# A change to a kernel

A Trainium2 kernel in raw Bass. Each change is traced through the code before it is run; then its result is given, and at the end why.

## The inputs

From the reference program:

~~~python
D_MODEL = 1024
BATCH = 1
SEQ = 512
DEPTH = 2
DEC_BATCH = 8
DEC_SEQ = 4
PAST_LEN = 2048
PAGE_SIZE = 128
MIX_WIDTH = D_MODEL
HEAD_DIM = 64
GLA_HEADS = 4
GLA_DV = (MIX_WIDTH // 2) // GLA_HEADS
GLA_DK = GLA_DV // 2
GLA_QK_W = GLA_HEADS * GLA_DK
GLA_V_W = GLA_HEADS * GLA_DV
GATE_RANK = 16
GATE_NORM = 16.0
GLA_CHUNK = 64
SWA_HEADS = (MIX_WIDTH - GLA_V_W) // HEAD_DIM
SWA_KV_HEADS = 2
SWA_GROUP = SWA_HEADS // SWA_KV_HEADS
SWA_Q_W = SWA_HEADS * HEAD_DIM
SWA_KV_W = SWA_KV_HEADS * HEAD_DIM
WINDOW = 128
ROT_DIM = HEAD_DIM // 4
ROPE_THETA = 500000.0
D_FF = 2816
EPS = 1e-6
IN_SPLITS = (GLA_QK_W, GLA_QK_W, GLA_V_W, GLA_V_W, GATE_RANK, SWA_Q_W, SWA_KV_W, SWA_KV_W)
IN_WIDTH = 2 * GLA_QK_W + 2 * GLA_V_W + GATE_RANK + SWA_Q_W + 2 * SWA_KV_W
kernel_name = 'hymba_gla_swa_macaron_step'
_drawn_inputs = setup_inputs
def setup_inputs(seed: int = 0) -> dict:
    key = jax.random.key(seed)
    ks = jax.random.split(key, 24)
    f32 = jnp.float32
    win_buf = min(WINDOW, PAST_LEN)
    def nrm(k, shape, scale):
        return jax.random.normal(k, shape, f32) * scale
    def gain(k, shape):
        return 1.0 + 0.02 * jax.random.normal(k, shape, f32)
    return {
        'x_prompt': nrm(ks[0], (BATCH, SEQ, D_MODEL), 1.0),
        'x_sample': nrm(ks[1], (DEC_BATCH, DEC_SEQ, D_MODEL), 1.0),
        'state_gla': nrm(ks[2], (DEPTH, DEC_BATCH, GLA_HEADS, GLA_DK, GLA_DV), 0.5),
        'cache_swa_k': nrm(ks[3], (DEPTH, DEC_BATCH, win_buf, SWA_KV_HEADS, HEAD_DIM), 1.0),
        'cache_swa_v': nrm(ks[4], (DEPTH, DEC_BATCH, win_buf, SWA_KV_HEADS, HEAD_DIM), 1.0),
        'norm_ffn1': gain(ks[5], (DEPTH, D_MODEL)),
        'w_ffn1_gu': nrm(ks[6], (DEPTH, D_MODEL, 2 * D_FF), D_MODEL ** -0.5),
        'w_ffn1_down': nrm(ks[7], (DEPTH, D_FF, D_MODEL), D_FF ** -0.5),
        'norm_mix': gain(ks[8], (DEPTH, D_MODEL)),
        'w_in': nrm(ks[9], (DEPTH, D_MODEL, IN_WIDTH), D_MODEL ** -0.5),
        'w_gate_up': nrm(ks[10], (DEPTH, GATE_RANK, GLA_QK_W), GATE_RANK ** -0.5),
        'b_gate': nrm(ks[11], (DEPTH, GLA_QK_W), 0.1),
        'gla_norm': gain(ks[12], (DEPTH, GLA_V_W)),
        'attn_sinks': nrm(ks[13], (DEPTH, SWA_HEADS), 0.5),
        'swa_norm': gain(ks[14], (DEPTH, SWA_Q_W)),
        'w_out': nrm(ks[15], (DEPTH, MIX_WIDTH, D_MODEL), MIX_WIDTH ** -0.5),
        'norm_ffn2': gain(ks[16], (DEPTH, D_MODEL)),
        'w_ffn2_gu': nrm(ks[17], (DEPTH, D_MODEL, 2 * D_FF), D_MODEL ** -0.5),
        'w_ffn2_down': nrm(ks[18], (DEPTH, D_FF, D_MODEL), D_FF ** -0.5),
        'norm_final': gain(ks[19], (D_MODEL,)),
    }
def setup_inputs(seed=0):
    import zlib
    import numpy as np
    out = dict(_drawn_inputs(seed))
    spreads = {}
    factors = {'norm_ffn1': 3.562,
     'gla_norm': 20.95,
     'attn_sinks': 4.601,
     'swa_norm': 12.931,
     'norm_ffn2': 6.334,
     'norm_final': 7.98}
    for name, (base, spread) in spreads.items():
        noise = np.random.default_rng([zlib.crc32(name.encode()), seed]).standard_normal(out[name].shape)
        drawn = base * np.exp(spread * noise) if base else spread * noise
        out[name] = __import__('jax').numpy.asarray(drawn.astype(out[name].dtype))
    for name, factor in factors.items():
        out[name] = (out[name] * factor).astype(out[name].dtype)
    return out
~~~

## The kernel

This version passes the check below. Parts that the changes do not touch are left out, as marked.

~~~python
from contextlib import ExitStack
import numpy as np
import concourse.bass as bass
from concourse import mybir
F32 = mybir.dt.float32
F32R = mybir.dt.float32r
I32 = mybir.dt.int32
ALU = mybir.AluOpType
ACT = mybir.ActivationFunctionType
AX_X = mybir.AxisListType.X
P = 128
D = 1024
DEPTH = 2
SEQ = 512
NB = 8
NT = 4
SAMP = NB * NT
T = SEQ + SAMP
TH = T // 2
KT = D // P
D_FF = 2816
FT = D_FF // P
WIN = 128
HD = 64
PAST = 2048
# ... lines 26 to 29 left out
GH = 4
# ... lines 31 to 33 left out
RING = 4
# ... lines 35 to 42 left out
NPAIR = 4
PHASE = FT // 2
N1 = PHASE - PLAIN
ND = KT // 2
GU2 = N1 + ND
NU = GU2 + PHASE + ND
NGU = N1 + PHASE
NPL = 2 * PLAIN
KH = KT // 2
WB = KH * P
PB = PLAIN * P
PL_GU = 2 * PLAIN
PL_MIX = PL_GU
PL_H1 = PL_MIX + CH_MIX
PL_LAYER = PL_H1 + PL_GU
assert PL_LAYER % RING == 0 and PL_H1 % RAW == 0 and PL_GU % RAW == 0 and PHASE == PLAIN + 2 * NPAIR and NU % 2
OPS = ["A11", "S1", "S2", "A12", "S4", "S3", "A22"]
SUMS = ["S1", "S3", "S2", "S4"]
POOL_LOW = ["A11", "A12", "S4", "S3", "A22"]
RHS = ["B11", "B21", "B22", "T2", "T3", "T4", "T1"]
PRODUCTS = {"A11": ("B11", 0, True), "S1": ("T1", 2, True), "S2": ("T2", 1, True), "A12": ("B21", 0, False),
            "S4": ("B22", 2, False), "S3": ("T3", 1, False), "A22": ("T4", 0, True)}
SETS = [PRODUCTS[op][0] for op in OPS]
B_ORDER = ["n11", "n12", "n13", "n14", "T1", "n21", "n22", "n23", "n24", "T2", "T3", "T4"]
SLAB = {"B11": 0, "B12": 1, "T1": 2, "B21": 3, "B22": 4, "T3": 5, "T2": 0, "T4": 1}
GU_PAIR = [2, 0, 1, 0, 1, 2]
HIGH_ORDER = ["B11", "T1", "B21", "B22", "T2", "T3", "T4"]
DVE_SETS = ["B11", "T2", "T3", "T4"]
POOL_SETS = ["T1", "B21", "B22"]
PIECES = [(0, P), (P, P), (TH, P), (TH + P, P), (2 * P, TH - 2 * P), (TH + 2 * P, TH - 2 * P)]
JOBS = ["kS", "vS", "qS0", "qS1", "qS2", "qS3", "a", "kG0", "z0", "kG1", "z1", "qG0", "qG1",
        "vG0", "vG1", "vG2", "vG3", "rG0", "rG1", "rG2", "squares", "rG3"] + [f"out{n}" for n in range(KT)]
UNITS = [(b, jj) for jj in range(2) for b in range(NBLK)]
def in_chunk(name):
    c = 0
    for n in IN_TILES:
        if n == name:
            return c
        c += 2 if n == "a" else 1
    raise KeyError(name)
def job_pair(i):
    return 2 if i == 0 else 0 if i == 2 else i % 2
def is_down(s):
    return N1 <= s < GU2 or s >= GU2 + PHASE
def tile_of(s):
    return PLAIN + s if s < N1 else PHASE + s - GU2
def place_of(f):
    g = f % PHASE
    if g < PLAIN:
        return "plain", g
    return ("left", "right")[(g - PLAIN) % 2], (g - PLAIN) // 2
def mixer_steps():
    n = len(UNITS)
    slot = {1: [("rope", 0)],
            2: [("vstr", 0), ("rope", 1), ("scan", 0)],
            3: [("rope", 2)],
            4: [("rope", 3)],
            6: [("rope", 4)],
            7: [("samp_q", 0)],
            10: [("gatef", 0), ("gatef", 1)],
            11: [("gate", 0)],
            12: [("decay", 0)],
# ... lines 105 to 124 stand in the diff
        steps.append(("in", i))
        if i == 0:
            steps.append(("norm", 0))
        if name != "squares":
            steps.append(("evac", i))
        mine = slot.get(i, [])
        if i in unit_slots:
            u = unit_slots.index(i)
            steps += [("pv", u - 2)] * (0 <= u - 2 < n)
            steps += [x for x in mine if x[0] == "vtr"]
            steps += [("score", u)] * (0 <= u < n)
            steps += [("ptr", u - 1)] * (0 <= u - 1 < n)
            steps += [x for x in mine if x[0] in ("rope", "samp_q", "gate", "decay", "keys")]
            steps += [("nrm", u)] * (0 <= u < n)
            mine = [x for x in mine if x not in steps]
        steps += mine
    return steps
def trunk(nc, xT, stream, gains, lparams, wa2, cos_t, sin_t, swa_mask, samp_mask, gla_mask,
          glas_mask, bmask, ident_d, s0_d, kc_d, vc_d, y_d, s_p_d, kv_p_d, s_s_d, k_s_d, v_s_d):
    U = T * 4
    base = -(-nc.sbuf_base // 64) * 64
    plan = {"at": base}
    def sb(name, shape, dt=F32, at=None):
        size = int(np.prod(shape[1:])) * 4
        if at is None:
            at = plan["at"]
            plan["at"] += -(-size // 64) * 64
        return nc.alloc_sbuf_tensor_at(name, list(shape), dt, offset=at)
    ctx = ExitStack()
    with ctx:
        big = plan["at"]
        plan["at"] += 4 * 7 * 2 * TH * 4 + FT * 2 * U
        rhs = [sb("rhs0", [P, KH, 2, 7, TH], F32R, at=big + 34 * U), sb("rhs1", [P, KH, 2, 7, TH], F32R, at=big)]
        act_c = [sb("act_c0", [P, NPAIR, 2, 7, TH], F32R, at=big),
                 sb("act_c1", [P, NPAIR, 2, 7, TH], F32R, at=big + 34 * U)]
        act_p = sb("act_p", [P, PLAIN, 2, T], F32R, at=big + 28 * U)
        h_end = sb("h_end", [P, 2, KT, T], F32R, at=big)
        h_mid = sb("h_mid", [P, 2, KT, T], F32R, at=big + 46 * U)
        hs = [h_end, h_mid]
        b_tmp = [sb("b_tmp0", [P, 6, KH, TH], at=big + 16 * U), sb("b_tmp1", [P, 6, KH, TH], at=big + 34 * U)]
        s_tmp0 = sb("s_tmp00", [P, 2, WB], at=big + 62 * U)
        pl_hi = [sb(f"pl_hi{i}", [P, PB], F32R, at=big + 62 * U + i * PB * 4) for i in range(2)]
        t2_buf = sb("t2_buf", [P, TH], at=big + 62 * U + 2 * PB * 4)
        d_tmp = [sb("d_tmp0", [P, 4, TH], at=big + 34 * U), sb("d_tmp1", [P, 4, TH], at=big + 16 * U)]
        d_sq = [sb("d_sq0", [P, 2, T], at=big + 42 * U), sb("d_sq1", [P, 2, T], at=big + 18 * U)]
        x = sb("x", [P, KT, T], at=big + 64 * U)
        arena = big + 2 * U
        s_ring = sb("s_ring", [P, 4, 2, P], at=big)
        sq_buf = sb("sq_buf", [P, 2, T], at=big + 62 * U)
        w_raw = sb("w_raw", [P, RAW, KT * P])
        w_hi = sb("w_hi", [P, RING, KT * P], F32R)
        w_lo = sb("w_lo", [P, RING, KT * P], F32R)
        s_tmp = []
        for half in range(2):
            last = (2 * ((half * PL_H1 + PL_GU) % RING) + len(OPS)) % (2 * RING) * WB * 4
            s_tmp.append([sb(f"s_tmp{half}{i}", [P, WB], at=plan["at"] - (2 - i) * RING * KT * P * 4 + last)
                          for i in range(2)])
        pl_raw = sb("pl_raw", [P, PB], at=plan["at"])
        rs = sb("rs", [P, T])
        pl_lo = [sb("pl_lo0", [P, PB], F32R, at=plan["at"])]
        g_buf = sb("g_buf", [P, 2, T])
        pl_lo.append(sb("pl_lo1", [P, PB], F32R, at=plan["at"]))
# ... lines 187 to 194 left out
        rt = sb("rt", [P, 5 * GH])
# ... lines 196 to 252 left out
        ps = ctx.enter_context(nc.psum_tensor("ps", [P, 8, 512], F32))
        def pair(i):
            return ps[:, 2 * i:2 * i + 2, 0:TH]
        def halves(ap):
            return ap.rearrange("p (h n) -> p h n", h=2)
        def operand(ring, j, half):
            at = (2 * ((half * PL_H1 + PL_GU) % RING) + j) % (2 * RING)
# ... lines 260 to 273 left out
        def banks(s, first, count, step=1):
# ... lines 275 to 302 left out
        def go_out():
# ... lines 304 to 311 left out
        lo_ready = sem("lo_ready")
# ... lines 313 to 375 left out
        m_names = ["loaded", "s0_loaded", "in_done", "in_used", "v_step", "a_step",
# ... lines 377 to 380 left out
                   "att_done", "att_out", "kv_done", "state_made", "o_done", "o_out", "ga_done",
                   "ga_out", "go_done", "go_out", "klm_made", "gkv_done", "gkv_used", "r_silu",
                   "gsq", "gss_done", "g_root", "g_recip", "gbc_done", "ssq", "s_added", "ssum_done", "s_root", "q_paired",
# ... lines 384 to 389 left out
        def earlier(pos, step):
            return sum(x[0] == step for x in STEPS[:pos])
# ... lines 392 to 414 left out
        def _(sp):
            def whole(l, p, c):
                n = l * PL_LAYER + p
                if n >= RAW:
                    sp.wait_ge(lo_ready, n + 1 - RAW)
# ... lines 420 to 430 left out
            def unit_blocks(l, half, s):
                n = unit(l, half, s)
                if s == 0:
                    ch = l * PL_LAYER + half * PL_H1 + PL_GU
                    sp.wait_ge(lo_ready, ch - 1)
                    block(l, half, s, "A11")
                    block(l, half, s, "A12")
                    sp.wait_ge(lo_ready, ch)
# ... lines 439 to 478 left out
            for l in range(DEPTH):
                ffn_half(l, 0)
                for q in range(2, CH_MIX):
                    whole(l, PL_MIX + q, CH_FFN + q)
# ... lines 483 to 489 left out
        def _(pool):
            pool.memset(ones[:, :], 1.0).then_inc(ones_set, 1)
            def low(l, p):
                pool.wait_ge(hi_ready, l * PL_LAYER + p + 1)
                pool.tensor_tensor(w_lo[:, p % RING, :], w_raw[:, p % RAW, :], w_hi[:, p % RING, :].bitcast(F32),
                                   ALU.subtract).then_inc(lo_ready, 1)
# ... lines 496 to 560 left out
            for l in range(DEPTH):
                for p in range(0 if l == 0 else RING, PL_GU):
                    low(l, p)
                units(l, 0)
                low(l, PL_MIX)
                plain_low(l, 0, NU - 1, 1)
                add_square(l, 0, KT - 3)
                low(l, PL_MIX + 1)
                add_square(l, 0, KT - 2)
                low(l, PL_MIX + 2)
                low(l, PL_MIX + 3)
                add_square(l, 0, KT - 1)
                for p in range(PL_MIX + RING, PL_H1):
# ... lines 574 to 578 left out
                for p in range(PL_H1 + RING, PL_LAYER):
# ... lines 580 to 593 left out
        def _(pe):
            def product(dst, slot, col, rhs_hi, rhs_lo, first, last):
                cols = slice(col, col + P)
                for w, r in ((w_hi, rhs_hi), (w_lo, rhs_hi), (w_hi, rhs_lo)):
                    for hf in range(2):
                        ins = pe.matmul(dst[:, hf, :], w[:, slot, cols], r[:, hf * TH:(hf + 1) * TH],
                                        start=first and w is w_hi and r is rhs_hi,
                                        stop=last and r is rhs_lo)
                return ins
            def model_tile(dst, chunk, slot, h, stage=None, middle=None):
                pe.wait_ge(lo_ready, chunk + 1)
                for k in range(KT):
# ... lines 606 to 609 left out
                    ins = product(dst, slot, k * P, h[:, 0, k, :], h[:, 1, k, :], k == 0, k == KT - 1)
# ... lines 611 to 690 left out
                        pe.wait_ge(copied, n + 1)
                    elif op == "S4":
                        pe.wait_ge(w_made, n + 1)
                    elif op == "S3":
                        pe.wait_ge(v_made, n + 1)
                    elif op == "A22" and s >= GU2 + PHASE and not is_final(l, half):
                        pe.wait_ge(part_low, part_count(l, half, 2 * (s - GU2 - PHASE), 0))
                    elif op == "A22" and is_down(s):
                        pe.wait_ge(x_out, 4 * d + 1)
                    elif op == "A22":
                        pe.wait_ge(top_silu, gu_before(l, half, s) + 1)
                    if first_down(s) and op in OPS[0:3]:
                        act_wait(l, half, s, op, NPAIR - 1)
                        unit_product(half, s, op, range(NPAIR - 1, NPAIR)).then_inc(prod_done, 1)
                        continue
                    operand_ready(n, op)
                    banks_free(l, half, s, op)
                    if first_down(s):
                        act_wait(l, half, s, op, NPAIR - 1)
                    unit_product(half, s, op).then_inc(prod_done, 1)
                    if is_down(s) and op == "A12":
                        pe.wait_ge(pl_low, 2 * d + 1)
                        plain_product(s, 0, 0, 0)
                    elif is_down(s) and op == "S4":
                        plain_product(s, 0, 2, 1)
                    elif is_down(s) and op == "A22":
                        pe.wait_ge(pl_low, 2 * d + 2)
                        plain_product(s, 1, 0, 0)
                        pe.wait_ge(u3_made, n + 1)
                        plain_product(s, 1, 1, 1)
            def ffn_half(l, half):
                ch = l * PL_LAYER + half * PL_H1
                fb = plains(l, half, 0)
                gb = (2 * l + half) * PLAIN
                stage = l * 3 + half * 2
                pe.wait_ge(*h_tile(stage, 4))
                for q in range(PL_GU):
                    if q == 3:
                        pe.wait_ge(act_ready, fb + 1)
                    elif q == 4:
                        pe.wait_ge(gate_scaled, gb + 2)
                    model_tile(pair(GU_PAIR[q]), ch + q, (half * PL_H1 + q) % RING, hs[half],
                               stage if q == 0 else None, stage if q == 1 else None).then_inc(chunk_done, 1)
                    if q == 0:
                        norm_sum(stage)
                for s in range(NU):
                    window(l, half, s)
            def output_half(ch, half, n, dst):
                c = CH_IN + half * 4 + n // 2
                pe.wait_ge(lo_ready, ch + (c + 1))
                slot = (PL_MIX + c) % RING
                for k in range(4):
                    if n == 0:
                        pe.wait_ge(m["mix_ready"], half * 4 + k + 1)
                    ins = product(dst, slot, (n % 2 * 4 + k) * P, *mixed(half * 4 + k),
                                  k == 0, k == 3)
                ins.then_inc(chunk_done if n % 2 else m["in_done"], 1)
            def square_sum(dst, squares):
                for hf in range(2):
                    ins = pe.matmul(dst[:, hf, :], ones[:, :], squares[:, hf * TH:(hf + 1) * TH],
                                    start=True, stop=True)
                return ins
# ... lines 753 to 760 stand in the diff
                        if i >= 3:
                            pe.wait_ge(m["in_used"], i - 1)
                        dst = pair(job_pair(i))
                        if name == "squares":
                            pe.wait_ge(m["s_added"], 1)
                            ins = square_sum(dst, sq_tile(0))
                            ins.then_inc(m["ssum_done"], 1)
                            continue
                        if name[:3] == "out":
                            output_half(ch, 0, int(name[3]), dst)
                            continue
                        if name[0] == "z":
                            pr = int(name[1])
                            pe.wait_ge(m["loaded"], 16 * N_LOADS)
                            pe.wait_ge(m["in_used"], JOBS.index("a") + 1)
                            for hf in range(2):
                                ins = pe.matmul(dst[:, hf, :], wa[0:16, pr * P:(pr + 1) * P],
                                                aT[0:16, hf * TH:(hf + 1) * TH], start=True, stop=True)
# ... lines 779 to 785 stand in the diff
                                    ins = product(dst, (PL_MIX + c + part) % RING, (k % 4) * P, h_mid[:, 0, k, :],
                                                  h_mid[:, 1, k, :], k == 0, k == KT - 1)
                                if part == 0:
                                    ins.then_inc(chunk_done, 1)
                        else:
                            ins = model_tile(dst, ch + c, (PL_MIX + c) % RING, h_mid,
                                             stage if i == 0 else None, stage if i == 1 else None)
                        ins.then_inc(chunk_done, 1)
                    elif step == "norm":
                        norm_sum(stage)
                    elif step == "vstr":
                        pe.wait_ge(m["in_used"], 2)
                        pe.wait_ge(rs_copied, l * 3 + 2)
                        for tb in range(5):
                            w = P if tb < 4 else SAMP
                            dst = ps[0:w, 6, tb * P:(tb + 1) * P] if tb < 4 else ps[0:w, 7, 0:P]
                            ins = pe.transpose(dst, vS[:, tb * P:tb * P + w], ident[:, :])
                        ins.then_inc(m["vst_done"], 1)
                    elif step == "score":
                        b, jj = UNITS[i]
                        pe.wait_ge(m["roped"], 2 * jj + 3)
                        if i >= 1:
                            pe.wait_ge(m["masked"], i)
                        k0 = max(b - 1, 0) * WIN
                        o = 0 if b else WIN
                        for g in range(2):
                            rows = slice(g * HD, (g + 1) * HD)
                            for uu in range(2):
                                ins = pe.matmul(ps[:, 4 + g, uu * 256 + o:(uu + 1) * 256],
                                                qS[rows, 2 * jj + uu, b * WIN:(b + 1) * WIN],
                                                kS[rows, k0:(b + 1) * WIN], start=True, stop=True)
                        ins.then_inc(m["score_done"], 1)
                    elif step == "ptr":
                        b, jj = UNITS[i]
                        pe.wait_ge(m["normed"], i + 1)
                        if i >= 1:
                            pe.wait_ge(m["attn_out"], i)
                        else:
                            pe.wait_ge(m["vst_out"], 2)
                        if earlier(pos, "vtr"):
                            pe.wait_ge(m["v_out"], earlier(pos, "vtr"))
                        for a in range(4):
                            for kb in range(0 if b else 1, 2):
                                o = (a % 2) * 256 + kb * WIN
                                ins = pe.transpose(ps[:, 6 + a // 2, o:o + WIN],
                                                   s_tile(i)[:, a * 256 + kb * WIN:a * 256 + (kb + 1) * WIN],
                                                   ident[:, :])
                        ins.then_inc(m["ptr_done"], 1)
                    elif step == "pv":
                        b, jj = UNITS[i]
                        pe.wait_ge(m["pt_out"], i + 1)
                        for a in range(4):
                            g, uu = divmod(a, 2)
                            for kb in range(0 if b else 1, 2):
                                o = a * 256 + kb * WIN
                                ins = pe.matmul(ps[g * HD:(g + 1) * HD, 6, uu * WIN:(uu + 1) * WIN],
                                                vs_tok[:, b - 1 + kb, g * HD:(g + 1) * HD], p_t[:, o:o + WIN],
                                                start=kb == (0 if b else 1), stop=kb == 1)
                        ins.then_inc(m["pv_done"], 1)
                    elif step == "samp_s":
                        pe.wait_ge(m["loaded"], 16 * N_LOADS)
                        pe.wait_ge(m["masked"], len(UNITS))
                        pe.wait_ge(m["q_set"], 1)
# ... lines 849 to 866 left out
                    elif step == "samp_o":
                        pe.wait_ge(m["st_out"], 2)
                        pe.wait_ge(m["v_out"], earlier(pos, "vtr"))
# ... lines 870 to 877 left out
                    elif step == "kltr":
# ... lines 879 to 890 left out
                    elif step == "vtr":
                        if i < 3:
                            pe.wait_ge(m["pt_out"], earlier(pos, "ptr"))
# ... lines 894 to 899 left out
                        if i < 4:
                            pe.wait_ge(m["in_used"], JOBS.index(f"vG{i}") + 1)
# ... lines 902 to 904 left out
                        else:
                            for h in range(GH):
# ... lines 907 to 909 left out
                    elif step == "kv":
                        pe.wait_ge(m["att_out"], i // 2 + 1)
                        rows = slice((i % 2) * CHUNK, (i % 2 + 1) * CHUNK)
                        for h in range(GH):
                            pr, hh = divmod(h, 2)
                            ins = pe.matmul(ps[hh * HD:(hh + 1) * HD, 4 + i % 2, pr * P:(pr + 1) * P],
                                            klT[rows, i // 2, h * HD:(h + 1) * HD],
                                            v_tok[rows, i // 2, h * P:(h + 1) * P], start=True, stop=True)
                        ins.then_inc(m["kv_done"], 1)
                    elif step == "att":
                        if i == 0:
                            pe.wait_ge(m["ga_out"], 1)
                        else:
                            pe.wait_ge(m["state_made"], 2 * i)
                        for h in range(GH):
                            pr, hh = divmod(h, 2)
                            rows = slice(hh * HD, (hh + 1) * HD)
                            ins = pe.matmul(ps[:, 4 + hh, pr * P:(pr + 1) * P], kG[rows, pr, i * P:(i + 1) * P],
                                            qG[rows, pr, i * P:(i + 1) * P], start=True, stop=True)
                        ins.then_inc(m["att_done"], 1)
                    elif step == "o":
                        pe.wait_ge(m["att_out"], i + 1)
                        pe.wait_ge(m["state_made"], 2 * i + 1)
                        if i == 0:
                            pe.wait_ge(m["go_out"], 1)
                        else:
                            pe.wait_ge(m["o_out"], i)
                        if earlier(pos, "gs_kv"):
                            pe.wait_ge(m["gkv_used"], earlier(pos, "gs_kv"))
                        for h in range(GH):
                            pr, hh = divmod(h, 2)
                            at, bank = pr * P, 6 + hh
                            pe.matmul(ps[:, bank, at:at + P], v_tok[:, i, h * P:(h + 1) * P],
                                      attm[:, i % 2, hh, pr, :], start=True, stop=False)
                            for c in (2 * i, 2 * i + 1):
                                if c == 0:
                                    continue
                                o = at + (c % 2) * CHUNK
                                ins = pe.matmul(ps[:, bank, o:o + CHUNK],
                                                s_ring[hh * HD:(hh + 1) * HD, c % 4, pr, :],
                                                qG[hh * HD:(hh + 1) * HD, pr, c * CHUNK:(c + 1) * CHUNK],
                                                start=False, stop=c == 2 * i + 1)
                        ins.then_inc(m["o_done"], 1)
                    elif step == "gs_att":
                        pe.wait_ge(m["kb_made"], 2)
                        pe.wait_ge(m["kl_out"], 3)
                        for h in range(GH):
                            pr, hh = divmod(h, 2)
                            rows = slice(hh * HD, (hh + 1) * HD)
                            ins = pe.matmul(ps[0:SAMP, 4 + hh, pr * SAMP:(pr + 1) * SAMP], kG[rows, pr, SEQ:T],
                                            qG[rows, pr, SEQ:T], start=True, stop=True)
                        ins.then_inc(m["ga_done"], 1)
                    elif step == "gs_o":
                        pe.wait_ge(m["ga_out"], 1)
                        pe.wait_ge(m["s0_loaded"], 16)
                        pe.wait_ge(m["v_out"], 5)
                        pe.wait_ge(m["q_paired"], 1)
                        for h in range(GH):
                            pr, hh = divmod(h, 2)
                            pe.matmul(go_out()[:, pr, :, hh, :], v_tok[0:SAMP, 4, h * P:(h + 1) * P],
                                      atts[0:SAMP, hh, pr, :].rearrange("p (b t) -> p b t", t=NT),
                                      start=h == 0, stop=False)
                        for pr in range(2):
                            for b in range(NB):
                                ins = pe.matmul(go_out()[:, pr, b, :, :], s0[:, b, pr, :], qd[:, pr, b, :, :],
                                                start=False, stop=pr == 1 and b == NB - 1)
                        ins.then_inc(m["go_done"], 1)
                    elif step == "gs_kv":
                        pe.wait_ge(m["klm_made"], i + 1)
                        pe.wait_ge(m["o_out"], earlier(pos, "o"))
                        if i >= 2:
                            pe.wait_ge(m["gkv_used"], i - 1)
                        for h in range(GH):
                            pr, hh = divmod(h, 2)
                            ins = pe.matmul(ps[hh * HD:(hh + 1) * HD, 6 + i % 2, pr * P:(pr + 1) * P],
                                            klm[0:SAMP, i % 2, h * HD:(h + 1) * HD],
                                            v_tok[0:SAMP, 4, h * P:(h + 1) * P], start=True, stop=True)
                        ins.then_inc(m["gkv_done"], 1)
                    elif step == "gss":
                        pe.wait_ge(m["gsq"], GH)
                        pe.wait_ge(m["att_out"], NBLK)
                        pe.wait_ge(m["state_made"], NCHK)
                        for h in range(GH):
                            for tb in range(5):
                                w = P if tb < 4 else SAMP
                                c = h * 4 + tb if tb < 4 else 16 + h
                                ins = pe.matmul(ps[0:w, 4, c:c + 1], sq_tile(h)[:, tb * P:tb * P + w],
                                                ones[:, 0:1], start=True, stop=True)
                        ins.then_inc(m["gss_done"], 1)
                    elif step == "gbc":
                        pe.wait_ge(m["g_recip"], 2)
                        if i == 1:
                            pe.wait_ge(m["gkv_used"], NB)
                            pe.wait_ge(m["o_out"], NBLK)
                        elif i >= 2:
                            pe.wait_ge(m["mix_made"], 4 + i - 1)
                        for tb in range(5):
                            w, c = (P, 4 * i + tb) if tb < 4 else (SAMP, 16 + i)
                            ins = pe.matmul(ps[:, 4 + 2 * (i % 2) + tb // 4, (tb % 4) * P:(tb % 4) * P + w],
                                            rt[0:w, c:c + 1].to_broadcast([w, P]), ident[0:w, 0:w],
                                            start=True, stop=True)
                        ins.then_inc(m["gbc_done"], 1)
                pe.wait_ge(m["gkv_used"], NB)
                for n in range(KT):
                    if n == 2:
                        pe.wait_ge(m["in_used"], len(JOBS))
                    if n >= 4:
                        pe.wait_ge(*h_tile(l * 3 + 2, n - 4))
                    output_half(ch, 1, n, pair((n + 2) % 4))
            pe.wait_ge(ones_set, 1)
            pe.wait_ge(start_loaded, 32)
            for l in range(DEPTH):
                ffn_half(l, 0)
                mixer(l)
                ffn_half(l, 1)
            norm_sum(DEPTH * 3)
            norm_spread(DEPTH * 3)
        @block.scalar
        def _(act):
            def high_part(l, p, freed=None):
                act.wait_ge(raw_loaded[p % RAW], l * (PL_LAYER // RAW * 16) + (p // RAW + 1) * 16)
                if freed is None:
                    act.wait_ge(chunk_done, l * PL_LAYER + p + 1 - RING)
                else:
                    act.wait_ge(prod_done, freed)
                act.activation(w_hi[:, p % RING, :], w_raw[:, p % RAW, :], ACT.Copy).then_inc(hi_ready, 1)
            def square(l, n):
                act.wait_ge(x_ready, x_count(l, n))
                act.activation(h_mid[:, 0, n, :], pair((n + 2) % 4), ACT.Copy,
                               scale=lp[:, LG + KT + n:LG + KT + n + 1])
                if n >= 3:
                    act.wait_ge(sq_added, (l * 3 + 1) * (KT - 2) + n - 2)
                dst = ssum[:, :] if n == 0 else sq_buf[:, n % 2, :]
                act.activation(halves(dst), pair((n + 2) % 4), ACT.Square).then_inc(sq_made, 1)
                act.activation(halves(x[:, n, :]), pair((n + 2) % 4), ACT.Copy).then_inc(x_kept, 1)
            def out_part(l, half, s, i):
# ... lines 1046 to 1055 left out
                dst = ssum[:, part] if n == 0 else d_sq[half][:, n % 2, part]
                act.activation(dst, src, ACT.Square).then_inc(part_sq, 1)
# ... lines 1058 to 1065 left out
            def rs_copy(phase):
                act.wait_ge(rs_spread, phase + 1)
                act.activation(halves(rs[:, :]), pair(3), ACT.Copy).then_inc(rs_copied, 1)
            def unit_high(l, half, s, op):
# ... lines 1070 to 1073 left out
                else:
                    act.wait_ge(chunk_done, l * PL_LAYER + half * PL_H1 + PL_GU - RING + j // 2 + 1)
# ... lines 1076 to 1130 left out
            def plain_act(l, half, f):
                act_part(l, half, f, pair(GU_PAIR[2 * f + 1]))
# ... lines 1133 to 1137 left out
            def window(l, half, s):
                n, last = unit(l, half, s), s == NU - 1
                kind = "down" if s and is_down(s - 1) else place_of(tile_of(s - 1))[0] if s else "plain"
                chunk = l * PL_LAYER + (PL_LAYER if half else PL_MIX)
# ... lines 1142 to 1226 left out
            def mixer(l):
                c0 = PL_MIX
# ... lines 1229 to 1233 left out
                for pos, (step, i) in enumerate(STEPS):
# ... lines 1235 to 1245 left out
                    elif step == "in":
                        name = JOBS[i]
                        if name[:3] == "out":
                            n = int(name[3])
                            if n % 2:
                                high_part(l, c0 + CH_IN + n // 2 + RING)
                        elif name[0] != "z" and name != "squares":
                            if i == 0:
                                root(l * 3 + 1)
                            for part in range(2 if name == "a" else 1):
                                c = in_chunk(name) + part
                                high_part(l, c0 + c + RING)
# ... lines 1258 to 1290 left out
                    elif step == "gatef":
                        z = (t1, shuf)[i]
                        act.wait_ge(m["in_used"], JOBS.index(f"z{i}") + 1)
# ... lines 1294 to 1305 left out
                    elif step == "vtr":
# ... lines 1307 to 1314 left out
                    elif step == "kltr":
# ... lines 1316 to 1330 left out
                    elif step == "silu":
                        act.wait_ge(m["in_used"], JOBS.index(f"rG{i}") + 1)
                        act.activation(rG[:, i, :], rG[:, i, :], ACT.Silu).then_inc(m["r_silu"], 1)
                    elif step == "ssq":
                        act.wait_ge(m["so_out"], 1)
                        act.activation(sq_tile(i), qS[:, i, :], ACT.Square).then_inc(m["ssq"], 1)
                    elif step == "s_norm":
                        act.wait_ge(m["ssum_done"], 1)
                        act.activation(halves(sq_tile(0)), pair(job_pair(JOBS.index("squares"))), ACT.Sqrt,
                                       bias=eps[:, :], scale=1.0 / (4 * P)).then_inc(m["s_root"], 1)
                    elif step == "gss":
# ... lines 1342 to 1346 left out
                    elif step in ("smix", "gmix"):
                        k = i + (4 if step == "gmix" else 0)
                        act.wait_ge(m["mix_made"], k + 1)
                        src = qS[:, i, :] if step == "smix" else a_buf[:, i % 2, :]
                        act.activation(mixed(k)[0], src, ACT.Copy).then_inc(m["mix_high"], 1)
                    elif step == "o":
# ... lines 1353 to 1358 left out
                        ins.then_inc(m["o_out"], 1)
                    elif step == "gs_o":
                        act.wait_ge(m["go_done"], 1)
                        for hh in range(2):
                            ins = act.activation(oG[:, hh:4:2, SEQ:T].rearrange("p h (b t) -> p h b t", t=NT),
                                                 go_out()[:, :, :, hh, :], ACT.Copy)
                        ins.then_inc(m["go_out"], 1)
                    elif step == "store_kv":
# ... lines 1367 to 1369 left out
                    elif step == "store":
# ... lines 1371 to 1374 left out
                    elif step == "gsq":
                        act.wait_ge(m["o_out"], NBLK)
                        act.wait_ge(m["go_out"], 1)
                        act.wait_ge(m["mix_made"], 4)
                        act.activation(sq_tile(i), oG[:, i, :], ACT.Square).then_inc(m["gsq"], 1)
                for n in range(KT):
                    square(l, n)
                    if n % 2:
                        high_part(l, c0 + CH_IN + 4 + n // 2 + RING)
# ... lines 1384 to 1391 left out
            for n in range(KT):
# ... lines 1393 to 1396 left out
                dst = ssum[:, :] if n == 0 else a_buf[:, n % 2, :]
# ... lines 1398 to 1400 left out
                act.activation(dst, x[:, n, :], ACT.Square).then_inc(sq_ready, 1)
# ... lines 1402 to 1413 left out
        def _(dve):
# ... lines 1415 to 1436 left out
            def low_h(l, n):
                g = LG + KT + n
                dve.wait_ge(x_kept, l * KT + n + 1)
                dve.scalar_tensor_tensor(out=halves(h_mid[:, 1, n, :]), in0=pair((n + 2) % 4), scalar=lp[:, g:g + 1],
                                         in1=halves(h_mid[:, 0, n, :].bitcast(F32)), op0=ALU.mult,
# ... lines 1442 to 1481 left out
            def plain_gate(l, half, f):
# ... lines 1483 to 1485 left out
                dve.tensor_tensor(halves(g_buf[:, 0, :]), pair(GU_PAIR[2 * f]), halves(rs[:, :]),
                                  ALU.mult).then_inc(gate_scaled, 1)
            def plain_up(l, half, f):
                dve.wait_ge(chunk_done, l * PL_LAYER + half * PL_H1 + 2 * f + 2)
                up = pair(GU_PAIR[2 * f + 1])
# ... lines 1491 to 1501 left out
            def plain_low(l, half, f):
                act_low(l, half, f, pair(GU_PAIR[2 * f + 1]))
# ... lines 1504 to 1533 left out
            def rhs_part(l, half, name):
# ... lines 1535 to 1538 left out
                if name[0] == "n":
                    k = int(name[2]) - 1 + (KH if name[1] == "2" else 0)
                    at = 3 if name[1] == "2" else 0
                    dve.scalar_tensor_tensor(out=b[:, at:at + 2, k % KH, :], in0=halves(x[:, k, :]),
                                             scalar=gain[:, k:k + 1], in1=pair(3), op0=ALU.mult,
# ... lines 1544 to 1723 left out
            def mixer(l):
                cb = l * PL_LAYER + PL_MIX
# ... lines 1726 to 1758 left out
                for pos, (step, i) in enumerate(STEPS):
# ... lines 1760 to 1770 left out
                    elif step == "evac":
                        name = JOBS[i]
                        src = pair(job_pair(i))
                        if name[:3] == "out":
                            n = int(name[3])
                            out_done(0, n)
                            dve.tensor_tensor(halves(x[:, n, :]), src, halves(x[:, n, :]),
                                              ALU.add).then_inc(m["in_used"], 1)
                            continue
                        if name[0] == "z":
                            pr = int(name[1])
                            dve.wait_ge(m["in_done"], pr + 1)
                            dve.tensor_scalar(halves((t1, shuf)[pr][:, :]), src, lp[:, BG + pr:BG + pr + 1],
                                              None, ALU.add).then_inc(m["in_used"], 1)
                            continue
                        c = in_chunk(name) + (1 if name == "a" else 0)
                        dst = {"kS": kS, "vS": vS, "a": aT}.get(name)
                        if dst is None:
                            t = {"kG": kG, "qG": qG, "vG": vG, "rG": rG, "qS": qS}[name[:2]]
                            dst = t[:, int(name[2]), :]
                        else:
                            dst = dst[:, :]
                        dve.wait_ge(chunk_done, cb + (c + 1))
                        dve.tensor_tensor(halves(dst), src, halves(rs[:, :]), ALU.mult)\
                           .then_inc(m["in_used"], 1)
                    elif step == "rope":
                        t = kS[:, :] if i == 0 else qS[:, i - 1, :]
                        dve.wait_ge(m["loaded"], 16 * N_LOADS)
                        dve.wait_ge(m["in_used"], (1, 3, 4, 5, 6)[i])
# ... lines 1800 to 1841 left out
                    elif step == "samp_o":
# ... lines 1843 to 1879 left out
                    elif step == "kv":
# ... lines 1881 to 1894 left out
                    elif step == "att":
# ... lines 1896 to 1906 left out
                    elif step == "gs_att":
# ... lines 1908 to 1921 left out
                    elif step == "gs_kv":
# ... lines 1923 to 1934 left out
                    elif step == "gss":
# ... lines 1936 to 1938 left out
                    elif step == "s_add":
                        dve.wait_ge(m["ssq"], 4)
# ... lines 1941 to 1943 left out
                    elif step == "s_norm":
                        dve.wait_ge(m["s_root"], 1)
                        dve.reciprocal(sq_tile(0), sq_tile(0)).then_inc(m["in_used"], 1)
                        dve.wait_ge(m["in_used"], JOBS.index("squares") + 1)
                    elif step == "smix":
# ... lines 1949 to 1955 left out
                    elif step == "gmix":
# ... lines 1957 to 1967 left out
                        if i == GH - 1:
                            low_part(7, a_buf[:, i % 2, :])
                dve.wait_ge(m["in_used"], len(JOBS))
                def evacuate(n):
                    out_done(1, n)
                    out = pair((n + 2) % 4)
# ... lines 1974 to 1993 left out
            for n in range(KT):
                g = LG + 2 * KT + n
                dve.scalar_tensor_tensor(out=halves(x[:, n, :]), in0=halves(x[:, n, :]), scalar=lp[:, g:g + 1],
                                         in1=pair(3), op0=ALU.mult, op1=ALU.mult).then_inc(y_ready, 1)
def constants():
    half = HD // 8
    inv = np.power(np.float32(500000.0), -np.arange(half, dtype=np.float32) * np.float32(2.0 / (2 * half)))
    pos = np.concatenate([np.arange(SEQ), np.tile(PAST + np.arange(NT), NB)]).astype(np.float32)
    ang = (pos[:, None] * inv[None, :].astype(np.float32)).astype(np.float32).T
# ... lines 2003 to 2016 left out
def weight_stream(w):
# ... lines 2018 to 2020 left out
    def down(a, dst):
        a = a.reshape(FT, P, KT, P).transpose(2, 1, 0, 3)
        for d in range(2 * ND):
            f0, n = d // ND * PHASE, d % ND * 2
            for i in range(2):
                for k in range(2):
                    blk = a[n + i][:, f0 + PLAIN + k:f0 + PHASE:2, :]
                    dst[3 * d + i, :, k * WB:(k + 1) * WB] = blk.reshape(P, WB)
                dst[3 * d + 2, :, i * PB:(i + 1) * PB] = a[n + i][:, f0:f0 + PLAIN, :].reshape(P, PB)
# ... lines 2030 to 2032 left out
    for l in range(DEPTH):
# ... lines 2034 to 2040 left out
        for name in IN_TILES:
            c = b + in_chunk(name)
# ... lines 2043 to 2059 left out
def kernel(**inputs):
# ... lines 2061 to 2100 left out
    kv = r["kv_p_d"].transpose(0, 1, 3, 2)
    kv_new = kv[:, :, WIN:].reshape(DEPTH, 2, NB, NT, P)
    k_s = np.concatenate([r["k_s_d"].transpose(0, 2, 3, 1), kv_new[:, 0]], 2)
    v_s = np.concatenate([r["v_s_d"].transpose(0, 2, 1, 3), kv_new[:, 1]], 2)
    s_p = r["s_p_d"].reshape(DEPTH, 1, 2, HD, 2, P).transpose(0, 1, 4, 2, 3, 5).reshape(DEPTH, 1, GH, HD, P)
    s_s = r["s_s_d"].reshape(DEPTH, 2, HD, NB, 2, P).transpose(0, 3, 4, 1, 2, 5).reshape(DEPTH, NB, GH, HD, P)
    return (y[:SEQ].reshape(1, SEQ, D), y[SEQ:].reshape(NB, NT, D), s_p,
            kv[:, 0, :WIN].reshape(DEPTH, 1, WIN, 2, HD), kv[:, 1, :WIN].reshape(DEPTH, 1, WIN, 2, HD),
            s_s, k_s.reshape(DEPTH, NB, WIN, 2, HD), v_s.reshape(DEPTH, NB, WIN, 2, HD))
~~~

## The check

Each version is built for the chip and then run in the instruction-level simulator with its race detector on. The run must end, and the outputs must be finite and agree with the reference within bounds. A version can fail by a data race, a semaphore race, a deadlock, NaN or inf, wrong values, a read of memory that it has not written, or a refusal by the build. The simulator fills memory that was never written with NaN and refuses most reads of bytes that still belong to an earlier tile.

## Change 1, to the kernel above

~~~diff
--- before.py
+++ after.py
@@ -105,20 +105,21 @@
             13: [("vtr", 0), ("keys", 0), ("gate", 1)],
             14: [("vtr", 1), ("decay", 1), ("samp_s", 0), ("nrm", n)],
             15: [("vtr", 2), ("keys", 1), ("samp_t", 0), ("kltr", 0), ("load_s0", 0)],
-            16: [("samp_o", 0), ("store_kv", 0), ("kltr", 1), ("kltr", 2), ("vtr", 3),
-                 ("vtr", 4), ("gs_att", 0)],
-            17: [("gs_o", 0), ("att", 0), ("kv", 0), ("kv", 1)] + [("ssq", j) for j in range(4)],
-            18: [("att", 1), ("o", 0), ("kv", 2), ("kv", 3), ("gs_kv", 0), ("gs_kv", 1), ("s_add", 0)],
-            19: [("att", 2), ("o", 1), ("kv", 4), ("kv", 5), ("gs_kv", 2), ("gs_kv", 3)],
-            20: [("s_norm", 0), ("smix", 0), ("smix", 1)],
-            21: [("att", 3), ("smix", 2), ("o", 2), ("kv", 6), ("kv", 7), ("smix", 3)] +
-                [("silu", j) for j in range(4)] + [("gs_kv", 4)],
-            22: [("o", 3)] + [("gsq", h) for h in range(GH)] + [("gs_kv", 5), ("gs_kv", 6)],
-            23: [("gss", 0), ("gs_kv", 7), ("store", 0)],
-            24: [("gbc", 0), ("gbc", 1), ("gmix", 0)],
-            25: [("gmix", 1), ("gbc", 2)],
-            26: [("gbc", 3), ("gmix", 2)],
-            27: [("gmix", 3)]}
+            16: [("samp_o", 0), ("store_kv", 0), ("pre", (17, 0, 2)), ("kltr", 1), ("kltr", 2), ("vtr", 3),
+                 ("pre", (17, 2, 4)), ("vtr", 4), ("gs_att", 0), ("pre", (17, 4, 6)), ("gs_o", 0), ("att", 0)],
+            17: [("kv", 0), ("kv", 1)] + [("ssq", j) for j in range(4)] +
+                [("pre", (18, 0, 2)), ("gs_kv", 0), ("gs_kv", 1), ("att", 1), ("pre", (18, 2, 4)), ("o", 0),
+                 ("kv", 2), ("kv", 3), ("pre", (18, 4, 6)), ("gs_kv", 2), ("gs_kv", 3), ("att", 2)],
+            18: [("o", 1), ("kv", 4), ("kv", 5), ("pre", (19, 0, 2)), ("gs_kv", 4), ("gs_kv", 5), ("att", 3),
+                 ("s_add", 0), ("pre", (19, 2, 4)), ("o", 2), ("kv", 6), ("kv", 7), ("pre", (19, 4, 6)),
+                 ("gs_kv", 6), ("gs_kv", 7)],
+            20: [("s_norm", 0), ("pre", (21, 0, 2)), ("smix", 0), ("o", 3), ("smix", 1), ("pre", (21, 2, 4)),
+                 ("smix", 2), ("store", 0)] + [("gsq", h) for h in range(GH)] + [("smix", 3), ("pre", (21, 4, 6))],
+            21: [("gss", 0)] + [("silu", j) for j in range(4)],
+            22: [("gbc", 0), ("gbc", 1), ("gmix", 0)],
+            23: [("gmix", 1), ("gbc", 2)],
+            24: [("gbc", 3), ("gmix", 2)],
+            25: [("gmix", 3)]}
     unit_slots = [4, 5, 6, 7, 9, 11, 12, 13, 14, 15]
     steps = [("load", 0)]
     for i, name in enumerate(JOBS):
@@ -753,8 +754,19 @@
             def mixer(l):
                 ch = l * PL_LAYER + PL_MIX
                 stage = l * 3 + 1
+                begun = {}
                 for pos, (step, i) in enumerate(STEPS):
-                    if step == "in":
+                    if step == "pre":
+                        i, k0, k1 = i
+                        c = in_chunk(JOBS[i])
+                        if k0 == 0:
+                            pe.wait_ge(m["in_used"], i - 1)
+                            pe.wait_ge(lo_ready, ch + c + 1)
+                        for k in range(k0, k1):
+                            product(pair(job_pair(i)), (PL_MIX + c) % RING, k * P, h_mid[:, 0, k, :], h_mid[:, 1, k, :],
+                                    k == 0, False)
+                        begun[i] = k1
+                    elif step == "in":
                         name = JOBS[i]
                         if i == 0:
                             pe.wait_ge(*h_tile(stage, 4))
@@ -779,7 +791,11 @@
                             ins.then_inc(m["in_done"], 1)
                             continue
                         c = in_chunk(name)
-                        if name == "a":
+                        if i in begun:
+                            for k in range(begun[i], KT):
+                                ins = product(dst, (PL_MIX + c) % RING, k * P, h_mid[:, 0, k, :], h_mid[:, 1, k, :],
+                                              False, k == KT - 1)
+                        elif name == "a":
                             for part in range(2):
                                 pe.wait_ge(lo_ready, ch + (c + part + 1))
                                 for k in range(4 * part, 4 * part + 4):
~~~

### Trace

1. The diff, hunk by hunk.
 - Schedule table, slot 16: adds `("pre", (17, ...))` pieces and pulls `gs_o` and `att 0` ahead of `in 17`. Banks 4 to 7.
 - Slot 17: `kv 0`, `kv 1`, `ssq`, then `gs_kv 0`, `gs_kv 1`, `att 1`, and only then `o 0`; later `kv 2`, `kv 3`, `gs_kv 2`, `gs_kv 3`, `att 2`; `pre` for job 18. `s_add` stays in slot 18.
 - Slots 18 to 25: `o 1` to `o 3`, `kv 4` to `kv 7`, `gs_kv 4` to `7`, `gsq`, `store`, `gss`, `silu`, `gbc`, `gmix` move earlier.
 - PE `mixer`: a `pre` branch issuing part of a job's products into `pair(job_pair(i))`, waiting on `in_used` and `lo_ready`.
 - PE `in`: a job in `begun` finishes products `begun[i]` to 7.

2. Job numbers: `JOBS` gives vG2 15, vG3 16, rG0 17, rG1 18, rG2 19, squares 20, rG3 21, out0 22. Pairs alternate, so 17, 19, 21 take pair 1 (banks 2, 3) and 16, 18, 20 take pair 0 (banks 0, 1).

3. Can `pre` overwrite a pair still being read? It waits `in_used >= i - 1`. For job 17 that is 16, meaning jobs 0 to 15 evacuated, and job 15 is the previous user of pair 1. For 18 it is 17, for 19 it is 18. For 21 it is 20, which includes job 19; the squares count comes from the `s_norm` reciprocal, later in DVE order. Each wait is met by an evac placed earlier in the list. Closed.

4. Is the split accumulation right? Pieces (0,2), (2,4), (4,6) leave `begun[i]` = 6, and `in` runs k = 6 and 7. `start` is true only at k = 0 on the first of the three factors; `stop` only at k = 7. Matmuls run between the pieces, but those printed write banks 4 to 7. By the Trainium skill's PSUM page a first matmul clears bits only in its own bank and quadrants, so the open sum in pair 0 or 1 keeps its bits. Closed for the printed steps.

5. Do the ring slots hold? `pre` waits `lo_ready >= ch + c + 1`. `high_part` for chunk c + 4 runs at the `in` of chunk c, several jobs ahead; it refills a slot only after that slot's `chunk_done`. The `begun` path falls to the common `ins.then_inc(chunk_done, 1)`, one increment per job. Closed.

6. Does `state_made` still allow `att` and `o`? `att 1` needs 2 (`kv 0`, `kv 1` before it), `att 2` needs 4, `att 3` needs 6. `o 0` needs 1, `o 1` 3, `o 2` 5, `o 3` 7, and the preceding `kv` steps number 4, 4, 6, 8 respectively. `attm` slots: `att 2` follows `o 0` and `att 3` follows `o 1` in the list. No cycle appears in printed lines; the DVE bodies are left out.

7. Can ACT block at `gsq`, which waits `mix_made >= 4`, when `smix 3` on ACT is listed after it? The increment comes from DVE's `smix 3`. ACT has already run `smix 0` to `smix 2`, so DVE can progress through the earlier high parts. The left-out DVE body would need to wait for ACT's own `smix 3` before its fourth increment, but ACT's `smix` itself waits `mix_made >= k + 1`. So no cycle there.

8. Banks 6 and 7 next. `o i` writes `bank = 6 + hh`; `gs_kv i` writes `ps[..., 6 + i % 2, pr * P:(pr + 1) * P]` on all partitions, columns 0 to 255. `gs_o` writes `go_out()`, whose body is left out. Its placement is still indicated: `o` has `if i == 0: pe.wait_ge(m["go_out"], 1)`, and o's outputs go only to banks 6 and 7. On PE that wait serves a purpose only if the ACT copy out of `go_out()` uses one of those banks. The tile is 2 x 8 x 2 x 4 = 128 floats, with a single `start=h == 0`, fitting one bank.

9. Who holds `gs_kv 0` back from the ACT read? In the old list `o 0` came before `gs_kv 0`, so PE had passed `go_out >= 1`, and `gs_kv 0` waited `o_out >= 1`. In the new list `gs_kv 0` comes first. Its waits are `klm_made >= 1` and `o_out >= earlier(pos, "o")`, now `o_out >= 0`, which is always met. `gs_kv 1` likewise; `i >= 2` is false for both. Together the pair writes both bank 6 and bank 7, so the exact bank of `go_out()` does not matter.

10. Does another wait between `gs_o` and `gs_kv 0` carry the order? PE passes, in sequence: `att 0` with `ga_out >= 1`, which `gs_o` had passed already; `in 17` with `in_used >= 16`; `kv 0` and `kv 1` with `att_out >= 1`; `pre 18` with `in_used >= 17` and chunk 17's `lo_ready`; then `klm_made >= 1`. `ga_out` and the `in_used` counts arise before the ACT copy or on DVE, independently of it. The high part behind that `lo_ready` was made by ACT several jobs earlier. `att_out` follows `att_done` in the DVE `att` step. None of them derives from ACT's `go_out` increment in the printed lines. The makers of `att_out` and `klm_made` are left out; printed code shows no `go_out` wait ahead of them.

11. What orders the ACT copy? It waits `go_done >= 1` and then makes two activations reading `go_out()`, the second with the increment. PE can meanwhile issue `gs_kv 0` and `gs_kv 1`. The PSUM page of the Trainium skill says engines are unarbitrated in one bank and quadrant, and that a TensorE write against a ScalarE read there is a collision even at disjoint columns. The real time between them may be long, since `kv` and `pre 18` intervene, but that is timing, not a semaphore order.

12. Do later `gs_kv` steps share the fault? `gs_kv 2` waits `o_out >= 1`, after `o 0` has waited `go_out`; 4 and 5 wait for 2 copies, 6 and 7 for 3. Those close. `o 0` itself waits `gkv_used >= 2`, so it is safe from `gs_kv`. `gss` waits `gsq >= 4` with `att_out` and `state_made` complete; `gbc 1` waits `gkv_used` and `o_out`. Closed.

13. Weighing: the `pre` mechanism and the state chain hold. The lost transitive wait on `go_out` ahead of `gs_kv 0` and `gs_kv 1` leaves a PE write and an ACT read in one PSUM bank unordered in both layers. The forecast is a data race; the residual doubt is a left-out wait before `klm_made` or `att_out`.

Verdict before the run: it fails with a data race (chance of passing: 20 in 100).

### Result

The version failed with a data race.

~~~text
PsumBankConflict: PSUM bank conflict (core 0): PE WRITE(ps) and the earlier Activation READ(ps) both use PSUM bank 6, partitions 0-31, and nothing orders them: the earlier instruction is Activation instruction #579 and engine PE is only synchronized with Activation instructions through #577.
Prior Instruction I-21508 : ACT Activation out=[dt.float32@oG_113_set+1056:[[2176, 128], [1088, 2], [1, 32]]] in=[dt.float32@ps_set+3076:[[4096, 128], [8, 16], [1, 4]], 0, 1, 0] func=ActivationFunctionType.Copy  update:S[m_go_out]++1
Current Instruction I-7595 :  PE Matmult wait:S[m_o_out]>=0 out=[dt.float32@ps_set+3072:[[4096, 64], [1, 128]]] in=[dt.float32@v_tok_119_set+2048:[[2560, 32], [1, 128]], dt.float32@klm_127_set:[[512, 32], [1, 64]]] start_tensor_calc=True stop_tensor_calc=True tile_size=(32, 64) tile_position=(0, 0) 
~~~

## Trying a fix

Step 9, with steps 10 and 11, found this fault: I-21508 is the ACT copy carrying the `go_out` increment, and I-7595 is PE's `gs_kv 0`, whose wait prints as `o_out>=0`; both use bank 6. The repair is an explicit `go_out` wait on PE before `gs_kv` writes.

~~~diff
--- before.py
+++ after.py
@@ -993,4 +993,5 @@
                     elif step == "gs_kv":
                         pe.wait_ge(m["klm_made"], i + 1)
+                        pe.wait_ge(m["go_out"], 1)
                         pe.wait_ge(m["o_out"], earlier(pos, "o"))
                         if i >= 2:
~~~

The increment sits on the second of two in-order ACT copies, so the wait puts both ahead of every `gs_kv` write. It adds no cycle: ACT reaches `gs_o` in slot 16, before `in 17`, and the copy waits only for `go_done`, which PE has already signalled. No count changes. The remaining doubt is a second fault hidden behind this one, in the left-out DVE bodies or in the earlier `gsq` and `store`; the printed bank waits for later steps hold. Chance of passing: 80 in 100.

The patched version passed the check.

The run confirms that the `go_out` wait in `gs_kv` closes the fault and that no second one stood behind it in the simulator; the patched version was not run on a chip. It gives up only the overlap of `gs_kv 0`, and of what PE issues after it, with the copies. Only the overlap of `gs_kv 0` was unsafe: `gs_kv 1` writes bank 7, and the copies read bank 6. For `gs_kv 2` to `7` the wait is redundant, because `o 0` has already passed it. The doubt about `gsq`, `store` and left-out bodies did not materialise.

## Why change 1 failed

PE and ACT may not use one PSUM bank and quadrant at the same time; the Trainium skill's PSUM page states this, and the message names such a pair that nothing orders. Before the change, `o 0` preceded `gs_kv 0`, so PE had passed the `go_out` wait and `o_out` had to reach 1. On a chip an overlap would be a `PSUM_COLLISION`, and an early write would destroy data not yet copied (not run).

The trace in hindsight. The forecast was right. Step 9 decided it, and step 10 closed the other routes.

Step 6 is false in "the preceding `kv` steps number 4, 4, 6, 8 respectively": before `o 0` stand only `kv 0` and `kv 1`, so the counts are 2, 4, 6, 8. The needs of 1, 3, 5 and 7 are still covered.

Step 1 gives slot 16 "Banks 4 to 7", but its `pre` pieces write pair 1, banks 2 and 3, as step 2 says. Step 1 also lists `silu` among the steps that move earlier, but the diff leaves it in slot 21.

Step 8 inferred the bank of `go_out()` from a wait, and the message confirms bank 6. Steps 7 and 10 leaned on left-out bodies. The message settles step 10, and the patched version's run ended without the block that step 7 considered.

To carry over. When steps are reordered in a schedule whose waits count earlier steps, recompute each count at the new place, and look for waits of other steps that no longer come first on the same engine. A lower count waits for less, and a count of 0 for nothing. Any order that came through the lost wait, and that no other wait or drain carries, goes with it, here the order after the PSUM bank's last reader.
